# A change to a kernel

A Trainium2 kernel in Tile. Each change is traced through the code before it is run; then its result is given, and at the end why.

## The reference

~~~python
import math
import jax, jax.numpy as jnp
from jax import lax
import numpy as np
D_MODEL = 2048
BATCH = 1
SEQ = 1024
DEPTH = 1
ATT_HEADS = 8
ATT_QK_DIM = 64
ATT_V_DIM = 2 * ATT_QK_DIM
D_ATT = ATT_HEADS * ATT_V_DIM
D_ATT_QK = ATT_HEADS * 2 * ATT_QK_DIM
Q_BLOCK = 128
D_SSM = D_MODEL // 2
SSM_GROUP = 16
SSM_GROUPS = D_SSM // SSM_GROUP
SSM_STATE = 64
DT_MIN = 1e-3
DT_MAX = 1e-1
IN_SIZES = (D_ATT_QK, D_ATT_QK, D_ATT, D_ATT, D_SSM, D_SSM, D_MODEL, D_MODEL)
N_IN = sum(IN_SIZES)
RMS_EPS = 1e-6
kernel_name = "hybrid_diffattn_s5_gated_block"
def rms_norm(x, gain):
    xf = x.astype(jnp.float32)
    y = xf * lax.rsqrt(jnp.mean(xf * xf, axis=-1, keepdims=True) + RMS_EPS)
    return (y * gain.astype(jnp.float32)).astype(x.dtype)
def lambda_init_fn(layer_idx):
    return 0.8 - 0.6 * math.exp(-0.3 * layer_idx)
def diff_attention(q, k, v, lam):
    bsz, seq = q.shape[0], q.shape[1]
    n_blocks = seq // Q_BLOCK
    scale = ATT_QK_DIM ** -0.5
    q_blocks = q.reshape(bsz, n_blocks, Q_BLOCK, ATT_HEADS, 2, ATT_QK_DIM).swapaxes(0, 1)
    k_pos = jnp.arange(seq)
    def one_block(args):
        q_blk, blk = args
        s = jnp.einsum('bqhcd,bkhcd->bhcqk', q_blk, k).astype(jnp.float32) * scale
        q_pos = blk * Q_BLOCK + jnp.arange(Q_BLOCK)
        causal = k_pos[None, :] <= q_pos[:, None]
        s = jnp.where(causal, s, -jnp.inf)
        p = jax.nn.softmax(s, axis=-1)
        w = p[:, :, 0] - lam * p[:, :, 1]
        return jnp.einsum('bhqk,bkhe->bqhe', w.astype(v.dtype), v)
    out = lax.map(one_block, (q_blocks, jnp.arange(n_blocks)))
    return out.swapaxes(0, 1).reshape(bsz, seq, ATT_HEADS, ATT_V_DIM)
def s5_branch(u, lam_re, lam_im, log_dt, b_re, b_im, c_re, c_im, d_skip, w_glu, b_glu):
    f32 = jnp.float32
    bsz, seq, _ = u.shape
    uf = u.astype(f32).reshape(bsz, seq, SSM_GROUPS, SSM_GROUP)
    dt = jnp.exp(log_dt.astype(f32))[:, None]
    lr = lam_re.astype(f32)
    li = lam_im.astype(f32)
    mag = jnp.exp(lr * dt)
    ab_re = mag * jnp.cos(li * dt)
    ab_im = mag * jnp.sin(li * dt)
    nr = ab_re - 1.0
    ni = ab_im
    den = lr * lr + li * li
    coef_re = (nr * lr + ni * li) / den
    coef_im = (ni * lr - nr * li) / den
    br = b_re.astype(f32)
    bi = b_im.astype(f32)
    bb_re = coef_re[..., None] * br - coef_im[..., None] * bi
    bb_im = coef_re[..., None] * bi + coef_im[..., None] * br
    bu_re = jnp.einsum('bsgc,gpc->bsgp', uf, bb_re)
    bu_im = jnp.einsum('bsgc,gpc->bsgp', uf, bb_im)
    a_re = jnp.broadcast_to(ab_re[None, None], (1, seq, SSM_GROUPS, SSM_STATE))
    a_im = jnp.broadcast_to(ab_im[None, None], (1, seq, SSM_GROUPS, SSM_STATE))
    def combine(e1, e2):
        a1r, a1i, b1r, b1i = e1
        a2r, a2i, b2r, b2i = e2
        return (a2r * a1r - a2i * a1i,
                a2r * a1i + a2i * a1r,
                a2r * b1r - a2i * b1i + b2r,
                a2r * b1i + a2i * b1r + b2i)
    _, _, xs_re, xs_im = lax.associative_scan(combine, (a_re, a_im, bu_re, bu_im), axis=1)
    y = (jnp.einsum('bsgp,gcp->bsgc', xs_re, c_re.astype(f32))
         - jnp.einsum('bsgp,gcp->bsgc', xs_im, c_im.astype(f32)))
    y = y.reshape(bsz, seq, D_SSM) + d_skip.astype(f32) * u.astype(f32)
    y = jax.nn.gelu(y.astype(u.dtype))
    return y * jax.nn.sigmoid(y @ w_glu + b_glu)
def setup_inputs(seed: int = 0) -> dict:
    key = jax.random.key(seed)
    ks = jax.random.split(key, 24)
    f32 = jnp.float32
    L = DEPTH
    def nrm(k, shape, std):
        return jax.random.normal(k, shape, f32) * std
    n_idx = jnp.arange(SSM_STATE, dtype=f32)
    lam_re = -0.5 + nrm(ks[10], (L, SSM_GROUPS, SSM_STATE), 0.01)
    lam_im = math.pi * n_idx[None, None, :] + nrm(ks[11], (L, SSM_GROUPS, SSM_STATE), 0.01)
    log_dt = jax.random.uniform(ks[12], (L, SSM_GROUPS), f32,
                                minval=math.log(DT_MIN), maxval=math.log(DT_MAX))
    return {
        "x": jax.random.normal(ks[0], (BATCH, SEQ, D_MODEL), f32),
        "ln_gain": 1.0 + nrm(ks[1], (L, D_MODEL), 0.02),
        "w_in": nrm(ks[2], (L, D_MODEL, N_IN), D_MODEL ** -0.5),
        "q_norm_gain": 1.0 + nrm(ks[3], (L, ATT_QK_DIM), 0.02),
        "k_norm_gain": 1.0 + nrm(ks[4], (L, ATT_QK_DIM), 0.02),
        "lambda_q1": nrm(ks[5], (L, ATT_QK_DIM), 0.1),
        "lambda_k1": nrm(ks[6], (L, ATT_QK_DIM), 0.1),
        "lambda_q2": nrm(ks[7], (L, ATT_QK_DIM), 0.1),
        "lambda_k2": nrm(ks[8], (L, ATT_QK_DIM), 0.1),
        "subln_gain": 1.0 + nrm(ks[9], (L, ATT_V_DIM), 0.02),
        "ssm_lambda_re": lam_re,
        "ssm_lambda_im": lam_im,
        "ssm_log_dt": log_dt,
        "ssm_b_re": nrm(ks[13], (L, SSM_GROUPS, SSM_STATE, SSM_GROUP), (2.0 * SSM_GROUP) ** -0.5),
        "ssm_b_im": nrm(ks[14], (L, SSM_GROUPS, SSM_STATE, SSM_GROUP), (2.0 * SSM_GROUP) ** -0.5),
        "ssm_c_re": nrm(ks[15], (L, SSM_GROUPS, SSM_GROUP, SSM_STATE), (2.0 * SSM_STATE) ** -0.5),
        "ssm_c_im": nrm(ks[16], (L, SSM_GROUPS, SSM_GROUP, SSM_STATE), (2.0 * SSM_STATE) ** -0.5),
        "ssm_d": 1.0 + nrm(ks[17], (L, D_SSM), 0.1),
        "w_glu": nrm(ks[18], (L, D_SSM, D_SSM), D_SSM ** -0.5),
        "b_glu": nrm(ks[19], (L, D_SSM), 0.01),
        "w_proj_att": nrm(ks[20], (L, D_ATT, D_MODEL), D_ATT ** -0.5),
        "w_proj_ssm": nrm(ks[21], (L, D_SSM, D_MODEL), D_SSM ** -0.5),
        "w_out": nrm(ks[22], (L, D_MODEL, D_MODEL), D_MODEL ** -0.5),
    }
def reference(x, ln_gain, w_in, q_norm_gain, k_norm_gain, lambda_q1, lambda_k1, lambda_q2,
              lambda_k2, subln_gain, ssm_lambda_re, ssm_lambda_im, ssm_log_dt, ssm_b_re,
              ssm_b_im, ssm_c_re, ssm_c_im, ssm_d, w_glu, b_glu, w_proj_att, w_proj_ssm, w_out):
    bsz, seq, _ = x.shape
    splits = [int(s) for s in np.cumsum(IN_SIZES)[:-1]]
    for l in range(DEPTH):
        lam_init = lambda_init_fn(l)
        h = rms_norm(x, ln_gain[l])
        proj = h @ w_in[l]
        q, k, v, z_att, u, z_ssm, g_att, g_ssm = jnp.split(proj, splits, axis=-1)
        q = rms_norm(q.reshape(bsz, seq, ATT_HEADS, 2, ATT_QK_DIM), q_norm_gain[l])
        k = rms_norm(k.reshape(bsz, seq, ATT_HEADS, 2, ATT_QK_DIM), k_norm_gain[l])
        v = v.reshape(bsz, seq, ATT_HEADS, ATT_V_DIM)
        lam = (jnp.exp(jnp.sum(lambda_q1[l].astype(jnp.float32) * lambda_k1[l].astype(jnp.float32)))
               - jnp.exp(jnp.sum(lambda_q2[l].astype(jnp.float32) * lambda_k2[l].astype(jnp.float32)))
               + lam_init)
        attn = diff_attention(q, k, v, lam)
        attn = rms_norm(attn, subln_gain[l]) * (1.0 - lam_init)
        y_att = attn.reshape(bsz, seq, D_ATT) * jax.nn.silu(z_att)
        y_ssm = s5_branch(u, ssm_lambda_re[l], ssm_lambda_im[l], ssm_log_dt[l], ssm_b_re[l],
                          ssm_b_im[l], ssm_c_re[l], ssm_c_im[l], ssm_d[l], w_glu[l], b_glu[l])
        y_ssm = y_ssm.astype(x.dtype) * jax.nn.silu(z_ssm)
        merged = (jax.nn.sigmoid(g_att) * (y_att @ w_proj_att[l])
                  + jax.nn.sigmoid(g_ssm) * (y_ssm @ w_proj_ssm[l]))
        x = x + merged @ w_out[l]
    return x
_drawn_inputs = setup_inputs
def setup_inputs(seed=0):
    import zlib
    import numpy as np
    out = dict(_drawn_inputs(seed))
    spreads = {}
    factors = {'ln_gain': 4.846,
     'q_norm_gain': 8.0,
     'k_norm_gain': 8.0,
     'lambda_q1': 200.0,
     'lambda_q2': 3.864,
     'lambda_k2': 5.941,
     'subln_gain': 38.651,
     'ssm_lambda_re': 64.0,
     'ssm_lambda_im': 61.696,
     'ssm_log_dt': 62.12,
     'ssm_b_re': 64.0,
     'ssm_b_im': 64.0,
     'ssm_c_re': 64.0,
     'ssm_c_im': 64.0,
     'ssm_d': 4.386,
     'b_glu': 186.821}
    for name, (base, spread) in spreads.items():
        noise = np.random.default_rng([zlib.crc32(name.encode()), seed]).standard_normal(out[name].shape)
        drawn = base * np.exp(spread * noise) if base else spread * noise
        out[name] = __import__('jax').numpy.asarray(drawn.astype(out[name].dtype))
    for name, factor in factors.items():
        out[name] = (out[name] * factor).astype(out[name].dtype)
    return out
~~~

## The kernel

This version passes the check below. Parts that the changes do not touch are left out, as marked.

~~~python
import math
from contextlib import ExitStack
import concourse.bass as bass
import concourse.tile as tile
from concourse import mybir
from concourse._compat import with_exitstack
from concourse.masks import make_identity
F32 = mybir.dt.float32
F32R = mybir.dt.float32r
I32 = mybir.dt.int32
AF = mybir.ActivationFunctionType
ALU = mybir.AluOpType
AX = mybir.AxisListType
PSUM = bass.MemoryType.PSUM
DRAM = bass.MemoryType.DRAM
P = 128
S = 1024
DM = 2048
H = 8
KT = DM // P
NT = S // P
G = 64
CH = 16
NST = 64
TC = 8
NPAIR = G // 2
NP = 1
WT = 512
EPS = 1e-6
LAM_INIT = 0.8 - 0.6 * math.exp(-0.3 * 0)
NEG = -1.0e30
C_LNG = 0
C_GQ = C_LNG + KT
C_GK = C_GQ + 1
C_SUB = C_GK + 1
C_BGLU = C_SUB + 1
C_LRE = C_BGLU + 8
C_LIM = C_LRE + NPAIR
C_LDT = C_LIM + NPAIR
C_D = C_LDT + NPAIR
N_SMALL = C_D + NPAIR
@with_exitstack
def hybrid_block(ctx: ExitStack, tc: tile.TileContext, x_t, x_n, w_t, w_v, w_glu, w_pa, w_ps,
                 w_out, small, lams, ssm_bc, out, dbg=None):
    nc = tc.nc
    V, A, Q, T, D = nc.vector, nc.scalar, nc.gpsimd, nc.tensor, nc.sync
    def after(ins, other):
        tc.add_manual_dep(ins.ins, other.ins.name,
                          mybir.DependencyInfo(mybir.DependencyClass.Sync, mybir.DependencyReason.DATA),
                          reason="order of loads")
    const = ctx.enter_context(tc.tile_pool(name="const", bufs=1))
    dram = ctx.enter_context(tc.tile_pool(name="dram", bufs=1, space=DRAM))
    wpool = ctx.enter_context(tc.tile_pool(name="wpool", bufs=3))
    def split(hi, lo, src, eng=None):
        A.activation(hi, src, AF.Copy)
        (eng or V).tensor_tensor(lo, src, hi.bitcast(F32), ALU.subtract)
    def load_w(src, n):
        raw = wpool.tile([P, n, WT // n], F32, name="w_raw", tag="w_raw", bufs=2)
        D.dma_start(raw, src)
        hi = wpool.tile([P, n, WT // n], F32R, name="w_hi", tag="w_hi")
        lo = wpool.tile([P, n, WT // n], F32R, name="w_lo", tag="w_lo")
        split(hi, lo, raw)
        return hi, lo
    def newton_rsqrt(pool, y, v, n):
        s = pool.tile(list(v.shape), F32, name=n + "_s", tag=n + "_s", bufs=1)
        yi = y.bitcast(I32)
        V.tensor_scalar(yi, v.bitcast(I32), 1, None, ALU.arith_shift_right)
        V.tensor_scalar(yi, yi, -1.0, float(0x5F3759DF), ALU.mult, ALU.add)
        for _ in range(4):
            V.tensor_tensor(s, y, y, ALU.mult)
            V.tensor_tensor(s, s, v, ALU.mult)
            V.tensor_scalar(s, s, -0.5, 1.5, ALU.mult, ALU.add)
            V.tensor_tensor(y, y, s, ALU.mult)
    def exact_exp(pool, out_, x, n):
        sh = list(x.shape)
        xc = pool.tile(sh, F32, name=n + "xc")
        kf = pool.tile(sh, F32, name=n + "kf")
        r = pool.tile(sh, F32, name=n + "r")
        p = pool.tile(sh, F32, name=n + "p")
        ki = pool.tile(sh, I32, name=n + "ki")
# ... lines 81 to 96 left out
    def exact_sincos(pool, sn, cs, th, n):
        sh = list(th.shape)
        def new(m):
            return pool.tile(sh, F32, name=n + m)
# ... lines 101 to 141 left out
    def cmul(eng, ore, oim, are, aim, bre, bim, t1, t2):
        eng.tensor_tensor(t1, are, bre, ALU.mult)
        eng.tensor_tensor(t2, aim, bim, ALU.mult)
        eng.tensor_tensor(ore, t1, t2, ALU.subtract)
        eng.tensor_tensor(t1, are, bim, ALU.mult)
        eng.tensor_tensor(t2, aim, bre, ALU.mult)
        eng.tensor_tensor(oim, t1, t2, ALU.add)
    sm = const.tile([P, N_SMALL], F32, name="sm")
    ident = const.tile([P, P], F32, name="ident")
    idr = const.tile([P, P], F32R, name="idr")
    maskr = const.tile([P, P], F32R, name="maskr")
    ones2 = const.tile([P, 2], F32, name="ones2")
    blk2 = const.tile([P, 2], F32, name="blk2")
    gqk = const.tile([P, 1], F32, name="gqk")
    sub8 = const.tile([P, 1], F32, name="sub8")
    nlam = const.tile([P, 1], F32, name="nlam")
    rstd = const.tile([P, NT], F32, name="rstd")
    qkss = const.tile([P, 32, NT], F32, name="qkss")
    d_k = dram.tile([H, P, S], F32, name="d_k")
    d_qs = [dram.tile([H, P, S], F32, name=f"d_q{i}") for i in range(2)]
    d_ks = [dram.tile([H, P, S], F32, name=f"d_k{i}") for i in range(2)]
    d_vs = [dram.tile([S, 1024], F32, name=f"d_v{i}") for i in range(2)]
    d_za = dram.tile([H, P, S], F32, name="d_za")
    d_zs = dram.tile([8, P, S], F32, name="d_zs")
    d_ga = dram.tile([KT, P, S], F32, name="d_ga")
    d_gs = dram.tile([KT, P, S], F32, name="d_gs")
    d_yg = dram.tile([8, P, S], F32, name="d_yg")
    d_ys = dram.tile([8, P, S], F32, name="d_ys")
    d_ps = dram.tile([KT, P, S], F32, name="d_ps")
    d_o = dram.tile([H, P, S], F32, name="d_o")
    d_row = dram.tile([1, S], F32, name="d_row")
    d_rk = dram.tile([16, S], F32, name="d_rk")
    d_f = dram.tile([H, S], F32, name="d_f")
    d_kz = dram.tile([NPAIR, 32, 256], F32, name="d_kz")
    D.dma_start(sm, small)
    make_identity(nc, ident)
    V.memset(ones2, 1.0)
    V.memset(blk2, 0.0)
    V.memset(blk2[0:64, 0:1], 1.0)
    V.memset(blk2[64:128, 1:2], 1.0)
    with tc.tile_pool(name="mk", bufs=1) as mk:
        maskt = mk.tile([P, P], F32, name="maskt")
        V.memset(maskt, 0.0)
        Q.affine_select(out=maskt, in_=maskt, compare_op=ALU.is_ge, fill=NEG, base=0,
                        pattern=[[-1, P]], channel_multiplier=1)
        V.tensor_copy(maskr, maskt)
        V.tensor_copy(idr, ident)
    V.tensor_tensor(gqk, sm[:, C_GQ:C_GQ + 1], sm[:, C_GK:C_GK + 1], ALU.mult)
    V.tensor_scalar(gqk, gqk, 0.125, None, ALU.mult)
    V.tensor_scalar(sub8, sm[:, C_SUB:C_SUB + 1], 1.0 - LAM_INIT, None, ALU.mult)
    def act_half(pool, loader):
        ah = [pool.tile([P, 512], F32R, name="ah", tag=f"ah{k}") for k in range(8)]
        al = [pool.tile([P, 512], F32R, name="al", tag=f"al{k}") for k in range(8)]
        for k in range(8):
            loader(k, ah[k], al[k])
        return ah, al
    def proj_half(src, a, ps):
        ah, al = a
        for k in range(8):
            if k % 4 == 0:
                wh, wl = load_w(src[:, k:k + 4], 4)
            for n, (w, b) in enumerate(((wh, ah), (wh, al), (wl, ah))):
                T.matmul(ps, lhsT=w[:, k % 4], rhs=b[k], start=(k == 0 and n == 0), stop=(k == 7 and n == 2))
        return ps
    def glu_half(t, act, psum, tag, ev, tags):
        tk = slice(t * 512, (t + 1) * 512)
        def ld(k, hi, lo):
            r = ev.tile([P, 512], F32, name="r", tag=tags[0])
            D.dma_start(r, d_yg[k, :, tk])
            split(hi, lo, r)
        a = act_half(act, ld)
        for ct in range(8):
            ps = proj_half(w_glu[ct], a, psum.tile([P, 512], F32, name="pg", tag=tag))
            sg = ev.tile([P, 512], F32, name="sg", tag=tags[1])
            A.activation(sg, ps, AF.Sigmoid, bias=sm[:, C_BGLU + ct:C_BGLU + ct + 1])
            r = ev.tile([P, 512], F32, name="r", tag=tags[0])
            D.dma_start(r, d_yg[ct, :, tk])
            z = ev.tile([P, 512], F32, name="z", tag=tags[2])
            D.dma_start(z, d_zs[ct, :, tk])
            Q.tensor_tensor(r, r, sg, ALU.mult)
            Q.tensor_tensor(r, r, z, ALU.mult)
            D.dma_start(d_ys[ct, :, tk], r)
    with ExitStack() as pa_ctx:
        hpool = pa_ctx.enter_context(tc.tile_pool(name="hpool", bufs=1))
        hh = [hpool.tile([P, S], F32R, name=f"hh{k}") for k in range(KT)]
        hl = [hpool.tile([P, S], F32R, name=f"hl{k}") for k in range(KT)]
        rbc = hpool.tile([P, S], F32, name="rbc")
        ssm_ctx = ExitStack()
        par = ssm_ctx.enter_context(tc.tile_pool(name="par", bufs=1, side="right"))
        acc = pa_ctx.enter_context(tc.tile_pool(name="acc", bufs=4, space=PSUM))
        sps = pa_ctx.enter_context(tc.tile_pool(name="sps", bufs=1, space=PSUM))
        first = load_w(w_t[8, :, 0:4], 4)
        pw = par.tile([P, 2, NPAIR, 9], F32, name="pw")
        coef = par.tile([P, 2, NPAIR], F32, name="coef")
        r8 = par.tile([P, NPAIR], F32, name="r8")
        elo = par.tile([P, 2, NPAIR, 16], F32, name="elo")
        ehi = par.tile([P, 2, NPAIR, 8], F32, name="ehi")
        idc = par.tile([32, CH], F32, name="idc")
        bd = par.tile([P, NP, 2, 32], F32, name="bd")
        cbh = par.tile([P, NP, 2, 256], F32R, name="cbh")
        cbl = par.tile([P, NP, 2, 256], F32R, name="cbl")
        sst = par.tile([P, 2, NP, P], F32, name="sst")
        stg = pa_ctx.enter_context(tc.tile_pool(name="stg", bufs=2))
        with tc.tile_pool(name="pro", bufs=1) as pro:
            for k in range(KT):
                xr = pro.tile([P, S], F32, name="xr", tag="xr", bufs=4)
# ... lines 248 to 251 left out
            s2 = pro.tile([P, 2, NT], F32, name="s2")
            ss = pro.tile([P, NT], F32, name="ss")
            for t in range(NT):
                for i in range(2):
                    xn = pro.tile([P, S], F32, name="xn", tag="xr", bufs=4)
# ... lines 257 to 261 left out
            rt = sps.tile([NT, P], F32, name="rt", tag="tr", bufs=2)
            T.transpose(rt, rstd, ident)
            rts = pro.tile([NT, P], F32, name="rts")
# ... lines 265 to 267 left out
        def params():
            with tc.tile_pool(name="pro2", bufs=1, side="right") as pro:
                params_(pro)
        def params_(pro):
            lm = pro.tile([P, 4, 64], F32, name="lm")
            D.dma_start(lm, lams.to_broadcast([P, 4, 64]))
            lp = pro.tile([P, 2, 64], F32, name="lp")
            V.tensor_tensor(lp, lm[:, 0:2], lm[:, 2:4], ALU.mult)
            ls = pro.tile([P, 2], F32, name="ls")
            V.tensor_reduce(ls, lp, AX.X, ALU.add)
            le = pro.tile([P, 2], F32, name="le")
# ... lines 279 to 281 left out
            def new(n):
                return pro.tile([P, NPAIR], F32, name=n)
# ... lines 284 to 296 left out
            pt1 = pro.tile([P, NPAIR, 8], F32, name="pt1")
            pt2 = pro.tile([P, NPAIR, 8], F32, name="pt2")
# ... lines 299 to 348 left out
            zz = pro.tile([P, 1, P], F32, name="zz")
# ... lines 350 to 352 left out
        def proj_t(src, pre=None):
            ps = [acc.tile([P, 512], F32, name="acc", tag="acc") for _ in range(2)]
            for k4 in range(0, KT, 4):
                wh, wl = pre if pre is not None and k4 == 0 else load_w(src[:, k4:k4 + 4], 4)
                for j in range(4):
                    k = k4 + j
                    for n, (w, a) in enumerate(((wh, hh), (wh, hl), (wl, hh))):
                        for t in range(2):
                            T.matmul(ps[t], lhsT=w[:, j], rhs=a[k][:, t * 512:(t + 1) * 512],
                                     start=(k == 0 and n == 0), stop=(k == KT - 1 and n == 2))
            return ps
        def ssm_tile(ct, ut):
            unat = sp.tile([P, 8, TC, CH], F32, name="unat", tag="b1")
            utv = ut.rearrange("p (c j) -> p j c", j=TC)
            for b in range(2):
                tp = sps.tile([P, 4, P], F32, name="tp", tag="tr", bufs=2)
                for j in range(4):
                    T.transpose(tp[:, j], utv[:, TC - 1 - (4 * b + j)], ident)
                A.activation(unat[:, :, 4 * b:4 * b + 4, :].rearrange("p g j c -> p j g c"),
                             tp.rearrange("p j (g c) -> p j g c", c=CH), AF.Copy)
            ynat = sp.tile([P, TC, 8, CH], F32, name="ynat", tag="b2")
            for q in range(4):
                ssm_unit(ct, q, unat, ynat)
            yt = sp.tile([P, P, TC], F32, name="yt", tag="b1")
            for b in range(2):
                tp = sps.tile([P, 4, P], F32, name="tp", tag="tr", bufs=2)
                for j in range(4):
                    T.transpose(tp[:, j], ynat[:, 4 * b + j].rearrange("p g c -> p (g c)"), ident)
                A.activation(yt[:, :, 4 * b:4 * b + 4].rearrange("p c j -> p j c"), tp, AF.Copy)
            D.dma_start(d_yg[ct], yt.rearrange("p c j -> p (c j)"))
        def ssm_unit(ct, q, unat, ynat):
            p0 = ct * 4 + q
            pr = slice(p0, p0 + NP)
            tp = sps.tile([P, 2, P], F32, name="tp", tag="tr", bufs=2)
            for g in range(2):
                T.transpose(tp[:, g], unat[:, 2 * q + g].rearrange("p j c -> p (j c)"), ident)
            uh = sp.tile([P, 2, P], F32R, name="uh")
            ul = sp.tile([P, 2, P], F32R, name="ul")
            split(uh, ul, tp)
            bc = sp.tile([P, NP, 4, CH], F32, name="bc")
            D.dma_start(bc, ssm_bc[:, pr])
            bb = sp.tile([P, 2, NP, CH], F32, name="bb")
            s1 = sp.tile([P, NP, 9, CH], F32, name="s1")
            s2 = sp.tile([P, NP, 9, CH], F32, name="s2")
            cf = [coef[:, i, pr].unsqueeze(2).to_broadcast([P, NP, CH]) for i in range(2)]
            cmul(Q, bb[:, 0], bb[:, 1], bc[:, :, 0], bc[:, :, 1], cf[0], cf[1], s1[:, :, 0], s2[:, :, 0])
            bp = sp.tile([P, 2, NP, TC, CH], F32, name="bp", tag="bp")
# ... lines 400 to 402 left out
            ca = sp.tile([P, 2, NP, 9, CH], F32, name="ca")
# ... lines 404 to 420 left out
            tp = sps.tile([P, NP, 2, 2, 64], F32, name="tp", tag="tr", bufs=2)
# ... lines 422 to 424 left out
            bh = sp.tile([P, 2, P], F32R, name="bh")
            bl = sp.tile([P, 2, P], F32R, name="bl")
            tpf = tp.rearrange("p r g i n -> p (r g) (i n)")
            split(bh, bl, tpf)
            gp = sps.tile([32, NP, P], F32, name="gp", tag="v")
# ... lines 430 to 433 left out
            gs = sp.tile([32, NP, P], F32, name="gs", tag="f1")
# ... lines 435 to 439 left out
            kr = sp.tile([P, 2, P], F32, name="kr", tag="bp")
# ... lines 441 to 444 left out
            kh = sp.tile([P, 2, P], F32R, name="kh")
            kl = sp.tile([P, 2, P], F32R, name="kl")
            split(kh, kl, kr, Q)
            vp = sps.tile([P, NP, 2, P], F32, name="vp", tag="v")
# ... lines 449 to 453 left out
            vs = sp.tile([P, 2, NP, P], F32, name="vs")
# ... lines 455 to 462 left out
            ex = sp.tile([P, 2, NP, 8, 16], F32, name="ex")
            eh = [ehi[:, i, pr].unsqueeze(3).to_broadcast([P, NP, 8, 16]) for i in range(2)]
            el = [elo[:, i, pr].unsqueeze(2).to_broadcast([P, NP, 8, 16]) for i in range(2)]
            e1 = sp.tile([P, NP, 8, 16], F32, name="e1", tag="s1")
            e2 = sp.tile([P, NP, 8, 16], F32, name="e2", tag="s2")
# ... lines 468 to 470 left out
            f1 = sp.tile([P, NP, P], F32, name="f1", tag="f1")
            f2 = sp.tile([P, NP, P], F32, name="f2")
            ro = sp.tile([P, 2, NP, P], F32, name="ro")
# ... lines 474 to 490 left out
            sh = sp.tile([P, 2, NP, P], F32R, name="sh")
            sl = sp.tile([P, 2, NP, P], F32R, name="sl")
            split(sh, sl, sst, Q)
            yp = sps.tile([P, NP, 256], F32, name="yp", tag="y")
            for r in range(NP):
                for i in range(2):
                    for m, (s, c) in enumerate(((sh, cbh), (sh, cbl), (sl, cbh))):
                        T.matmul(yp[:, r], lhsT=s[:, i, r], rhs=c[:, r, i],
                                 start=(i == 0 and m == 0), stop=False, skip_group_check=True)
                for g2 in range(2):
                    g = 2 * r + g2
                    for m, (u, k) in enumerate(((uh, kh), (uh, kl), (ul, kh))):
                        T.matmul(yp[:, r, g2 * P:(g2 + 1) * P], lhsT=u[:, g], rhs=k[:, g],
                                 start=False, stop=(m == 2), skip_group_check=True)
            ypf = yp.rearrange("p r n -> p (r n)")
            w1 = sp.tile([P, 256], F32, name="w1", tag="ro")
# ... lines 507 to 513 left out
        rq = const.tile([P, 32, NT], F32, name="rq")
        nrq = const.tile([P, 16, NT], F32, name="nrq")
        def qk_norms():
            r2 = stg.tile([P, 1, NT], F32, name="r2")
            V.tensor_tensor(r2[:, 0], rstd, rstd, ALU.mult)
            V.tensor_scalar(qkss, qkss, 1.0 / 64, None, ALU.mult)
            V.tensor_tensor(qkss, qkss, r2.to_broadcast([P, 32, NT]), ALU.mult)
            V.tensor_scalar(qkss, qkss, EPS, None, ALU.add)
            newton_rsqrt(stg, rq, qkss, "rq")
            r3 = stg.tile([P, 1, NT], F32, name="r3")
            V.tensor_copy(r3[:, 0], rstd)
            V.tensor_tensor(rq, rq, r3.to_broadcast([P, 32, NT]), ALU.mult)
            rkp = sps.tile([P, P], F32, name="rkp", tag="tr", bufs=2)
            T.transpose(rkp, rq[:, 16:32].rearrange("p a t -> p (a t)"), ident)
            rks = stg.tile([P, P], F32, name="rks", bufs=1)
            V.tensor_copy(rks, rkp)
            D.dma_start(d_rk.rearrange("a (t p) -> (a t) p", p=P), rks)
            V.tensor_scalar(nrq, rq[:, 0:16], -1.0, None, ALU.mult)
        def norms(src, col, t):
            sq = stg.tile([P, 512], F32, name="sq", tag="sq")
            A.activation(sq, src, AF.Square)
            sp_ = sps.tile([P, 4, 2], F32, name="ssq_", tag="tr", bufs=2)
            for j in range(4):
                T.matmul(sp_[:, j], lhsT=sq[:, j * P:(j + 1) * P], rhs=blk2, start=True, stop=True)
            V.tensor_copy(qkss[:, col:col + 2, 4 * t:4 * t + 4], sp_.rearrange("p j c -> p c j"))
        def store2(dst, hi, lo):
            for d_, s_ in zip(dst, (hi, lo)):
                D.dma_start(d_, s_.bitcast(F32))
        def split_tiles():
            return (stg.tile([P, 512], F32R, name="sh_", tag="sh_"),
                    stg.tile([P, 512], F32R, name="sl_", tag="sl_", bufs=1))
        def evac_q(ps, h):
            for t in range(2):
                tk = slice(t * 512, (t + 1) * 512)
                hi, lo = split_tiles()
                A.activation(hi, ps[t], AF.Copy, scale=gqk)
                V.scalar_tensor_tensor(lo, ps[t], gqk, hi.bitcast(F32), ALU.mult, ALU.subtract)
                store2([d[h, :, tk] for d in d_qs], hi, lo)
                norms(ps[t], 2 * h, t)
        def evac_k(ps, h):
            for t in range(2):
                st = stg.tile([P, 512], F32, name="st", tag="st")
                A.activation(st, ps[t], AF.Copy)
                D.dma_start(d_k[h, :, t * 512:(t + 1) * 512], st)
                norms(ps[t], 16 + 2 * h, t)
        def norm_k(h):
            for t in range(2):
                tk = slice(t * 512, (t + 1) * 512)
                st = stg.tile([P, 512], F32, name="st", tag="st")
                D.dma_start(st, d_k[h, :, tk])
                rb = stg.tile([P, 512], F32, name="rb", tag="sq")
                for c in range(2):
                    D.dma_start(rb[64 * c:64 * c + 64], d_rk[2 * h + c:2 * h + c + 1, tk].to_broadcast([64, 512]))
                V.tensor_tensor(st, st, rb, ALU.mult)
                hi, lo = split_tiles()
                split(hi, lo, st)
                store2([d[h, :, tk] for d in d_ks], hi, lo)
        def evac_gate(ps, dst, silu):
            for t in range(2):
                st = stg.tile([P, 512], F32, name="st", tag="st")
                sg = stg.tile([P, 512], F32, name="sg", tag="sq")
                V.tensor_tensor(st, ps[t], rbc[:, t * 512:(t + 1) * 512], ALU.mult)
                A.activation(sg, st, AF.Sigmoid)
                if silu:
                    Q.tensor_tensor(st, st, sg, ALU.mult)
                    D.dma_start(dst[:, t * 512:(t + 1) * 512], st)
                else:
                    D.dma_start(dst[:, t * 512:(t + 1) * 512], sg)
        def do_u(ct):
            ps = proj_t(w_t[ct], None)
            ut = sp.tile([P, S], F32, name="ut", tag="b2")
            for t in range(2):
                V.tensor_tensor(ut[:, t * 512:(t + 1) * 512], ps[t], rbc[:, t * 512:(t + 1) * 512], ALU.mult)
            return ut
        rest = []
        for i in range(8):
            rest += [("q", i), ("k", i)]
        rest += [("nk", 0)]
        for i in range(8):
            rest += [("za", i), ("zs", i), ("ga", 2 * i), ("ga", 2 * i + 1),
                     ("gs", 2 * i), ("gs", 2 * i + 1)]
        def do_rest(todo, pre=None):
            for kind, i in todo:
                if kind == "q":
                    evac_q(proj_t(w_t[8 + i], pre), i)
                    pre = None
                elif kind == "k":
                    evac_k(proj_t(w_t[16 + i]), i)
                elif kind == "nk":
                    qk_norms()
                    for h in range(H):
                        norm_k(h)
                elif kind == "za":
                    evac_gate(proj_t(w_t[24 + i]), d_za[i], True)
                elif kind == "zs":
                    evac_gate(proj_t(w_t[32 + i]), d_zs[i], True)
                elif kind == "ga":
                    evac_gate(proj_t(w_t[40 + i]), d_ga[i], False)
                else:
                    evac_gate(proj_t(w_t[56 + i]), d_gs[i], False)
        def do_v(vst):
            for cb in range(2):
                for th in range(2):
                    ps = [acc.tile([P, 512], F32, name="acc", tag="acc") for _ in range(4)]
                    for k in range(KT):
                        wh, wl = load_w(w_v[cb, :, k:k + 1], 1)
                        for t in range(4):
                            tt = slice((4 * th + t) * P, (4 * th + t + 1) * P)
                            for n, (a, w) in enumerate(((hh, wh), (hh, wl), (hl, wh))):
                                T.matmul(ps[t], lhsT=a[k][:, tt], rhs=w[:, 0],
                                         start=(k == 0 and n == 0), stop=(k == KT - 1 and n == 2))
                    for t in range(4):
                        tt = 4 * th + t
                        hi, lo = (vst.tile([P, 512], F32R, name=n, tag=n) for n in ("vsh", "vsl"))
                        A.activation(hi, ps[t], AF.Copy, scale=rstd[:, tt:tt + 1])
                        V.scalar_tensor_tensor(lo, ps[t], rstd[:, tt:tt + 1], hi.bitcast(F32), ALU.mult, ALU.subtract)
                        store2([d[tt * P:(tt + 1) * P, cb * 512:(cb + 1) * 512] for d in d_vs], hi, lo)
        do_rest(rest[:3], first)
        params()
        sp = ssm_ctx.enter_context(tc.tile_pool(name="sp", bufs=1, side="right"))
        do_rest(rest[3:17])
        rest = rest[17:]
        per = 6
        for ct in range(8):
            ut = do_u(ct)
            ssm_tile(ct, ut)
            do_rest(rest[:per])
            rest = rest[per:]
        ssm_ctx.close()
        with tc.tile_pool(name="vst", bufs=4, side="right") as vst:
            do_v(vst)
        act = ctx.enter_context(tc.tile_pool(name="act", bufs=1, side="right"))
        do_rest(rest)
        glu_half(0, act, acc, "acc", stg, ("st", "sq", "sh_"))
    sums = const.tile([P, H, NT, 2], F32, name="sums")
    ssq = const.tile([P, H, NT], F32, name="ssq")
    ev = ctx.enter_context(tc.tile_pool(name="ev", bufs=2, side="right"))
    with ExitStack() as at:
        kq = at.enter_context(tc.tile_pool(name="kq", bufs=2))
        pp = at.enter_context(tc.tile_pool(name="pp", bufs=2))
        tiny = at.enter_context(tc.tile_pool(name="tiny", bufs=6))
        ssp = at.enter_context(tc.tile_pool(name="ssp", bufs=2, space=PSUM))
        tps = at.enter_context(tc.tile_pool(name="tps", bufs=1, space=PSUM))
        ac2 = at.enter_context(tc.tile_pool(name="ac2", bufs=1, space=PSUM))
        marks = {}
        def head(h):
            def load(dst, src):
                ins = D.dma_start(dst.bitcast(F32), src)
                if h == 1:
                    after(ins, marks["exp0"])
            qs, kh, kl = [], [], []
            for c in range(2):
                rows = slice(64 * c, 64 * c + 64)
                q_, k1, k2 = (kq.tile([P, S], F32R, name=n, tag=f"{n}{c}") for n in ("qs", "kh", "kl"))
                for e in range(2):
                    load(q_[64 * e:64 * e + 64], d_qs[e][h, rows])
                    load(k1[64 * e:64 * e + 64], d_ks[0][h, rows])
                    load(k2[64 * e:64 * e + 64], d_ks[1][h, rows])
                qs.append(q_)
                kh.append(k1)
                kl.append(k2)
            vh, vl = (kq.tile([P, NT, P], F32R, name=n, tag=n) for n in ("vh", "vl"))
            for v_, d_ in zip((vh, vl), d_vs):
                load(v_, d_[:, h * P:(h + 1) * P].rearrange("(t p) c -> p t c", p=P))
            for qb in range(2):
                nk = 4 * qb + 4
                wth = pp.tile([P, nk, 512], F32R, name="wth", tag=f"wth{qb}", bufs=1)
                wtl = pp.tile([P, nk, 512], F32R, name="wtl", tag=f"wtl{qb}", bufs=1)
                for t in range(4):
# ... lines 683 to 685 left out
                    for c in range(2):
                        sps_ = ssp.tile([P, S], F32, name="s", tag="s")
# ... lines 688 to 695 left out
                        mx = tiny.tile([P, 1], F32, name="mx", tag="mx")
                        V.tensor_reduce(mx, sps_[:, 0:w], AX.X, ALU.max)
                        V.tensor_tensor(mx, mx, nrq[:, 2 * h + c, tt:tt + 1], ALU.mult)
                        pe = pp.tile([P, S], F32, name="pe", tag=f"pe{c}")
                        if c == 0:
                            su = tiny.tile([P, 2], F32, name="su", tag="su")
# ... lines 702 to 707 left out
                    rr = tiny.tile([P, 1], F32, name="rr", tag="rr")
                    V.scalar_tensor_tensor(rr, rs[:, 1:2], su[:, 0:1], nlam, ALU.mult, ALU.mult)
                    V.scalar_tensor_tensor(pc[0][:, 0:w], pc[1][:, 0:w], rr, pc[0][:, 0:w], ALU.mult, ALU.add)
                    for j0 in range(0, tt + 1, 4):
                        n = min(4, tt + 1 - j0)
                        tp = tps.tile([P, 4, P], F32, name="tp", tag="tp", bufs=2)
# ... lines 714 to 717 left out
                op = tps.tile([P, 512], F32, name="op", tag="op")
                for j in range(nk):
                    q0 = max(0, j - 4 * qb) * P
                    for m, (v_, w_) in enumerate(((vh, wth), (vh, wtl), (vl, wth))):
                        T.matmul(op[:, q0:], lhsT=v_[:, j], rhs=w_[:, j, q0:],
                                 start=(j == 0 and m == 0), stop=(j == nk - 1 and m == 2),
                                 skip_group_check=True)
                os_ = pp.tile([P, 512], F32, name="os", tag="os")
                A.activation(os_, op, AF.Copy)
                D.dma_start(d_o[h, :, qb * 512:(qb + 1) * 512], os_)
                sq = pp.tile([P, 512], F32, name="osq", tag="osq")
                A.activation(sq, op, AF.Square)
                sm_ = tps.tile([P, 4, 2], F32, name="osm", tag="tp", bufs=2)
                for t in range(4):
                    T.matmul(sm_[:, t], lhsT=sq[:, t * P:(t + 1) * P], rhs=ones2, start=True, stop=True)
                V.tensor_copy(ssq[:, h, 4 * qb:4 * qb + 4], sm_[:, :, 0])
        for h in range(H):
            head(h)
        fr = tiny.tile([P, H, NT], F32, name="fr", tag="fr", bufs=1)
        V.tensor_scalar(ssq, ssq, 1.0 / P, None, ALU.mult)
        V.tensor_tensor(ssq, ssq, sums[:, :, :, 0], ALU.mult)
        V.tensor_tensor(ssq, ssq, sums[:, :, :, 0], ALU.mult)
        V.tensor_scalar(ssq, ssq, EPS, None, ALU.add)
        newton_rsqrt(tiny, fr, ssq, "fr")
        V.tensor_tensor(fr, fr, sums[:, :, :, 0], ALU.mult)
        fp = tps.tile([64, P], F32, name="fp", tag="tp", bufs=2)
        T.transpose(fp, fr.rearrange("p h t -> p (h t)"), ident)
        fs = tiny.tile([64, P], F32, name="fs", tag="fs", bufs=1)
        V.tensor_copy(fs, fp)
        D.dma_start(d_f.rearrange("h (t p) -> (h t) p", p=P), fs)
        glu_half(1, act, ac2, "pc", ev, ("r", "sg", "z"))
        for t in range(2):
            tk = slice(t * 512, (t + 1) * 512)
            def ld(k, hi, lo):
                r = ev.tile([P, 512], F32, name="r", tag="r")
                ins = D.dma_start(r, d_ys[k, :, tk])
                if t == 1 and k == 0:
                    after(ins, marks["exp7"])
                split(hi, lo, r)
            a = act_half(act, ld)
            for ct in range(KT):
                ps = proj_half(w_ps[ct], a, ac2.tile([P, 512], F32, name="pc", tag="pc"))
                z = ev.tile([P, 512], F32, name="z", tag="z")
                D.dma_start(z, d_gs[ct, :, tk])
                V.tensor_tensor(z, z, ps, ALU.mult)
                D.dma_start(d_ps[ct, :, tk], z)
    mg = ctx.enter_context(tc.tile_pool(name="mg", bufs=1))
    po = ctx.enter_context(tc.tile_pool(name="po", bufs=6, space=PSUM))
    ac3 = ctx.enter_context(tc.tile_pool(name="ac3", bufs=2, space=PSUM))
    halves = []
    for t in range(2):
        tk = slice(t * 512, (t + 1) * 512)
        def ld(k, hi, lo):
            r = ev.tile([P, 512], F32, name="r", tag="r")
            D.dma_start(r, d_o[k, :, tk])
            f = ev.tile([P, 512], F32, name="f", tag="sg")
            D.dma_start(f, d_f[k:k + 1, tk].to_broadcast([P, 512]))
            z = ev.tile([P, 512], F32, name="z", tag="z")
            D.dma_start(z, d_za[k, :, tk])
            V.scalar_tensor_tensor(r, r, sub8, f, ALU.mult, ALU.mult)
            V.tensor_tensor(r, r, z, ALU.mult)
            split(hi, lo, r)
        halves.append(act_half(mg if t == 0 else act, ld))
    for t in range(2):
        tk = slice(t * 512, (t + 1) * 512)
        mh, ml = [], []
        for ct in range(KT):
            ps = proj_half(w_pa[ct], halves[t], ac3.tile([P, 512], F32, name="pc", tag="pc"))
            z = ev.tile([P, 512], F32, name="z", tag="z")
            D.dma_start(z, d_ga[ct, :, tk])
            r = ev.tile([P, 512], F32, name="r", tag="r")
            D.dma_start(r, d_ps[ct, :, tk])
            V.tensor_tensor(z, z, ps, ALU.mult)
            V.tensor_tensor(r, r, z, ALU.add)
            mh.append(mg.tile([P, 512], F32R, name="mh", tag=f"mh{ct}"))
            ml.append(mg.tile([P, 512], F32R, name="ml", tag=f"ml{ct}"))
            split(mh[ct], ml[ct], r)
        for cb in range(4):
            ps = [po.tile([P, 512], F32, name="o", tag="o") for _ in range(4)]
            for k in range(KT):
                wh, wl = load_w(w_out[cb, :, k:k + 1], 1)
                for i in range(4):
                    tt = slice(i * P, (i + 1) * P)
                    for n, (a, w) in enumerate(((mh, wh), (mh, wl), (ml, wh))):
                        T.matmul(ps[i], lhsT=a[k][:, tt], rhs=w[:, 0],
                                 start=(k == 0 and n == 0), stop=(k == KT - 1 and n == 2))
            for i in range(4):
                tt = slice((4 * t + i) * P, (4 * t + i + 1) * P)
                r = ev.tile([P, 512], F32, name="r", tag="r")
                D.dma_start(r, x_n[tt, cb * 512:(cb + 1) * 512])
# ... lines 808 to 815 left out
    def rep(a):
        return np.concatenate([a, a], axis=0)
# ... lines 818 to 824 left out
    def tiles(m):
        k, n = m.shape
        return m.reshape(k // P, P, n // P, P).transpose(2, 1, 0, 3)
    def wide(m):
        k, n = m.shape
        return m.reshape(k // P, P, n // 512, 512).transpose(2, 1, 0, 3)
# ... lines 831 to 834 left out
    d["w_ps"] = tiles(f["w_proj_ssm"][0])
    d["w_out"] = wide(f["w_out"][0])
    def pairs(a):
        a = a.reshape((NPAIR, 2, NST) + a.shape[2:])
        a = np.moveaxis(a, 0, 2)
        return a.reshape((P,) + a.shape[2:])
# ... lines 841 to 853 left out
_INS = ["x_t", "x_n", "w_t", "w_v", "w_glu", "w_pa", "w_ps", "w_out", "small", "lams", "ssm_bc"]
def kernel(**inputs):
# ... lines 856 to 861 left out
    for name in _INS:
        a = _np.ascontiguousarray(laid[name])
        arrays[f"in_{name}_dram"] = a
        args.append(nc.dram_tensor(f"in_{name}_dram", a.shape, mybir.dt.from_np(a.dtype), kind="ExternalInput").ap())
    args.append(nc.dram_tensor("out_0_dram", (S, DM), F32, kind="ExternalOutput").ap())
# ... lines 867 to 871 left out
~~~

## The check

Each version is built for the chip and then run in the instruction-level simulator with its race detector on. The run must end, and the outputs must be finite and agree with the reference within bounds. A version can fail by a data race, a semaphore race, a deadlock, NaN or inf, wrong values, a read of memory that it has not written, or a refusal by the build. The simulator fills memory that was never written with NaN and refuses most reads of bytes that still belong to an earlier tile. Tile gives a tile its slot at its first write; tiles of one tag take their slots in the order in which the code first writes them, while other ready work may be reordered; a deadlock over slots is found when the kernel is built. The race detector takes semaphore waits and drains, with what follows from them, as order. Queue order serves between TensorE's matmuls and transposes, except in the row-tile case below; on another engine it does not order a compute instruction's write after an earlier compute instruction's read, whatever the distance. It also counts as data races, when nothing orders them, two engines on one PSUM bank and 32-partition quadrant, reads included; two matmuls from different row tiles of one tiling mode into one bank and quadrant; and two Pool instructions in which different Q7 cores both read or both write the same 16 partitions, the cores being counted from each operand's start partition. A wait on an engine's compute instruction covers its earlier compute instructions. Most reads of SBUF or PSUM bytes last written under another tensor's name are refused, padding included.

## Change 1, to the kernel above

~~~diff
--- before.py
+++ after.py
@@ -151,12 +151,11 @@
     idr = const.tile([P, P], F32R, name="idr")
     maskr = const.tile([P, P], F32R, name="maskr")
     ones2 = const.tile([P, 2], F32, name="ones2")
-    blk2 = const.tile([P, 2], F32, name="blk2")
+    sel = const.tile([P, 160], F32R, name="sel")
     gqk = const.tile([P, 1], F32, name="gqk")
     sub8 = const.tile([P, 1], F32, name="sub8")
     nlam = const.tile([P, 1], F32, name="nlam")
     rstd = const.tile([P, NT], F32, name="rstd")
-    qkss = const.tile([P, 32, NT], F32, name="qkss")
     d_k = dram.tile([H, P, S], F32, name="d_k")
     d_qs = [dram.tile([H, P, S], F32, name=f"d_q{i}") for i in range(2)]
     d_ks = [dram.tile([H, P, S], F32, name=f"d_k{i}") for i in range(2)]
@@ -176,9 +175,9 @@
     D.dma_start(sm, small)
     make_identity(nc, ident)
     V.memset(ones2, 1.0)
-    V.memset(blk2, 0.0)
-    V.memset(blk2[0:64, 0:1], 1.0)
-    V.memset(blk2[64:128, 1:2], 1.0)
+    V.memset(sel.bitcast(F32), 0.0)
+    V.memset(sel[0:64, 32:33].bitcast(F32), 1.0)
+    V.memset(sel[64:128, 33:34].bitcast(F32), 1.0)
     with tc.tile_pool(name="mk", bufs=1) as mk:
         maskt = mk.tile([P, P], F32, name="maskt")
         V.memset(maskt, 0.0)
@@ -218,8 +217,8 @@
             D.dma_start(r, d_yg[ct, :, tk])
             z = ev.tile([P, 512], F32, name="z", tag=tags[2])
             D.dma_start(z, d_zs[ct, :, tk])
-            Q.tensor_tensor(r, r, sg, ALU.mult)
-            Q.tensor_tensor(r, r, z, ALU.mult)
+            V.tensor_tensor(r, r, sg, ALU.mult)
+            V.tensor_tensor(r, r, z, ALU.mult)
             D.dma_start(d_ys[ct, :, tk], r)
     with ExitStack() as pa_ctx:
         hpool = pa_ctx.enter_context(tc.tile_pool(name="hpool", bufs=1))
@@ -511,31 +510,33 @@
             V.tensor_tensor(ynat[:, :, 2 * q:2 * q + 2, :].rearrange("p j g c -> p g j c"),
                             w1.rearrange("p (g j c) -> p g j c", g=2, c=CH),
                             yp.rearrange("p r (g j c) -> p (r g) j c", g=2, c=CH), ALU.mult)
-        rq = const.tile([P, 32, NT], F32, name="rq")
+        rq = const.tile([P, 16, NT], F32, name="rq")
         nrq = const.tile([P, 16, NT], F32, name="nrq")
+        nps = [sps.tile([P, 512], F32, name=f"nps{t}", tag=("v", "y")[t]) for t in range(2)]
         def qk_norms():
-            r2 = stg.tile([P, 1, NT], F32, name="r2")
-            V.tensor_tensor(r2[:, 0], rstd, rstd, ALU.mult)
-            V.tensor_scalar(qkss, qkss, 1.0 / 64, None, ALU.mult)
-            V.tensor_tensor(qkss, qkss, r2.to_broadcast([P, 32, NT]), ALU.mult)
-            V.tensor_scalar(qkss, qkss, EPS, None, ALU.add)
-            newton_rsqrt(stg, rq, qkss, "rq")
-            r3 = stg.tile([P, 1, NT], F32, name="r3")
-            V.tensor_copy(r3[:, 0], rstd)
-            V.tensor_tensor(rq, rq, r3.to_broadcast([P, 32, NT]), ALU.mult)
-            rkp = sps.tile([P, P], F32, name="rkp", tag="tr", bufs=2)
-            T.transpose(rkp, rq[:, 16:32].rearrange("p a t -> p (a t)"), ident)
-            rks = stg.tile([P, P], F32, name="rks", bufs=1)
-            V.tensor_copy(rks, rkp)
-            D.dma_start(d_rk.rearrange("a (t p) -> (a t) p", p=P), rks)
-            V.tensor_scalar(nrq, rq[:, 0:16], -1.0, None, ALU.mult)
-        def norms(src, col, t):
+            for t in range(2):
+                rb = rbc[0:32, t * 512:(t + 1) * 512]
+                v = stg.tile([32, 512], F32, name="nv", tag="st")
+                y = stg.tile([32, 512], F32, name="ny", tag="sq")
+                V.scalar_tensor_tensor(v, nps[t][0:32], 1.0 / 64, rb, ALU.mult, ALU.mult)
+                V.tensor_tensor(v, v, rb, ALU.mult)
+                V.tensor_scalar(v, v, EPS, None, ALU.add)
+                newton_rsqrt(stg, y, v, "nr")
+                V.tensor_tensor(y, y, rb, ALU.mult)
+                D.dma_start(d_rk[:, t * 512:(t + 1) * 512], y[16:32])
+                tp = sps.tile([P, 4, 32], F32, name="rqp", tag="tr", bufs=2)
+                for j in range(4):
+                    T.transpose(tp[:, j], y[:, j * P:(j + 1) * P], ident[0:32, 0:32])
+                V.tensor_copy(rq[:, :, 4 * t:4 * t + 4].rearrange("p a t -> p t a"), tp[:, :, 0:16])
+            V.tensor_scalar(nrq, rq, -1.0, None, ALU.mult)
+        def norms(src, row, t):
             sq = stg.tile([P, 512], F32, name="sq", tag="sq")
             A.activation(sq, src, AF.Square)
-            sp_ = sps.tile([P, 4, 2], F32, name="ssq_", tag="tr", bufs=2)
-            for j in range(4):
-                T.matmul(sp_[:, j], lhsT=sq[:, j * P:(j + 1) * P], rhs=blk2, start=True, stop=True)
-            V.tensor_copy(qkss[:, col:col + 2, 4 * t:4 * t + 4], sp_.rearrange("p j c -> p c j"))
+            hi, lo = split_tiles()
+            split(hi, lo, sq)
+            for n, m in enumerate((hi, lo)):
+                T.matmul(nps[t], lhsT=sel[:, 32 - row:160 - row], rhs=m,
+                         start=(row == 0 and n == 0), stop=(row == 30 and n == 1), skip_group_check=True)
         def store2(dst, hi, lo):
             for d_, s_ in zip(dst, (hi, lo)):
                 D.dma_start(d_, s_.bitcast(F32))
@@ -589,9 +590,8 @@
         for i in range(8):
             rest += [("q", i), ("k", i)]
         rest += [("nk", 0)]
-        for i in range(8):
-            rest += [("za", i), ("zs", i), ("ga", 2 * i), ("ga", 2 * i + 1),
-                     ("gs", 2 * i), ("gs", 2 * i + 1)]
+        rest += [("zs", i) for i in range(8)] + [("za", i) for i in range(8)]
+        rest += [("gs", i) for i in range(KT)] + [("ga", i) for i in range(KT)]
         def do_rest(todo, pre=None):
             for kind, i in todo:
                 if kind == "q":
@@ -633,7 +633,7 @@
         sp = ssm_ctx.enter_context(tc.tile_pool(name="sp", bufs=1, side="right"))
         do_rest(rest[3:17])
         rest = rest[17:]
-        per = 6
+        per = 5
         for ct in range(8):
             ut = do_u(ct)
             ssm_tile(ct, ut)
@@ -643,11 +643,25 @@
         with tc.tile_pool(name="vst", bufs=4, side="right") as vst:
             do_v(vst)
         act = ctx.enter_context(tc.tile_pool(name="act", bufs=1, side="right"))
+        glu_half(0, act, acc, "acc", stg, ("st", "sq", "sh_"))
         do_rest(rest)
-        glu_half(0, act, acc, "acc", stg, ("st", "sq", "sh_"))
+        glu_half(1, act, acc, "acc", stg, ("st", "sq", "sh_"))
     sums = const.tile([P, H, NT, 2], F32, name="sums")
     ssq = const.tile([P, H, NT], F32, name="ssq")
     ev = ctx.enter_context(tc.tile_pool(name="ev", bufs=2, side="right"))
+    def ps_half(t, psum):
+        tk = slice(t * 512, (t + 1) * 512)
+        def ld(k, hi, lo):
+            r = ev.tile([P, 512], F32, name="r", tag="r")
+            D.dma_start(r, d_ys[k, :, tk])
+            split(hi, lo, r)
+        a = act_half(act, ld)
+        for ct in range(KT):
+            ps = proj_half(w_ps[ct], a, psum.tile([P, 512], F32, name="pc", tag="pc"))
+            z = ev.tile([P, 512], F32, name="z", tag="z")
+            D.dma_start(z, d_gs[ct, :, tk])
+            V.tensor_tensor(z, z, ps, ALU.mult)
+            D.dma_start(d_ps[ct, :, tk], z)
     with ExitStack() as at:
         kq = at.enter_context(tc.tile_pool(name="kq", bufs=2))
         pp = at.enter_context(tc.tile_pool(name="pp", bufs=2))
@@ -745,39 +759,27 @@
         fs = tiny.tile([64, P], F32, name="fs", tag="fs", bufs=1)
         V.tensor_copy(fs, fp)
         D.dma_start(d_f.rearrange("h (t p) -> (h t) p", p=P), fs)
-        glu_half(1, act, ac2, "pc", ev, ("r", "sg", "z"))
-        for t in range(2):
-            tk = slice(t * 512, (t + 1) * 512)
-            def ld(k, hi, lo):
-                r = ev.tile([P, 512], F32, name="r", tag="r")
-                ins = D.dma_start(r, d_ys[k, :, tk])
-                if t == 1 and k == 0:
-                    after(ins, marks["exp7"])
-                split(hi, lo, r)
-            a = act_half(act, ld)
-            for ct in range(KT):
-                ps = proj_half(w_ps[ct], a, ac2.tile([P, 512], F32, name="pc", tag="pc"))
-                z = ev.tile([P, 512], F32, name="z", tag="z")
-                D.dma_start(z, d_gs[ct, :, tk])
-                V.tensor_tensor(z, z, ps, ALU.mult)
-                D.dma_start(d_ps[ct, :, tk], z)
+        ps_half(0, ac2)
     mg = ctx.enter_context(tc.tile_pool(name="mg", bufs=1))
     po = ctx.enter_context(tc.tile_pool(name="po", bufs=6, space=PSUM))
     ac3 = ctx.enter_context(tc.tile_pool(name="ac3", bufs=2, space=PSUM))
-    halves = []
-    for t in range(2):
+    prp = ctx.enter_context(tc.tile_pool(name="prp", bufs=3))
+    def pa_inputs(t, pool):
         tk = slice(t * 512, (t + 1) * 512)
         def ld(k, hi, lo):
-            r = ev.tile([P, 512], F32, name="r", tag="r")
+            r = prp.tile([P, 512], F32, name="pr", tag="pr")
             D.dma_start(r, d_o[k, :, tk])
-            f = ev.tile([P, 512], F32, name="f", tag="sg")
+            z = prp.tile([P, 512], F32, name="pz", tag="pz")
+            D.dma_start(z, d_za[k, :, tk])
+            f = prp.tile([P, 512], F32, name="pf", tag="pf")
             D.dma_start(f, d_f[k:k + 1, tk].to_broadcast([P, 512]))
-            z = ev.tile([P, 512], F32, name="z", tag="z")
-            D.dma_start(z, d_za[k, :, tk])
             V.scalar_tensor_tensor(r, r, sub8, f, ALU.mult, ALU.mult)
             V.tensor_tensor(r, r, z, ALU.mult)
             split(hi, lo, r)
-        halves.append(act_half(mg if t == 0 else act, ld))
+        return act_half(pool, ld)
+    halves = [pa_inputs(0, mg)]
+    ps_half(1, ac3)
+    halves.append(pa_inputs(1, act))
     for t in range(2):
         tk = slice(t * 512, (t + 1) * 512)
         mh, ml = [], []
~~~

### Trace

1. The diff in order.
   - `blk2` and `qkss` go; `sel` [128,160] F32R arrives, zeroed and given two strips of ones through `bitcast(F32)`.
   - `glu_half`: two multiplies move from `Q` to `V`, in place on `r`.
   - `rq` shrinks to [128,16,8]; `nps[0]`, `nps[1]` are [128,512] PSUM tiles under sps tags "v" and "y".
   - `qk_norms` is rewritten on [32,512] tiles (tags "st", "sq", "nr_s", "tr"). `norms` squares, splits and matmuls into `nps[t]`.
   - `rest` is reordered to zs, za, gs, ga, and `per` goes from 6 to 5.
   - `glu_half(0)` moves before the last `do_rest`; `glu_half(1)` moves into the first phase with `acc`/`stg`.
   - `ps_half` replaces the inline loop: half 0 on `ac2`, half 1 on `ac3`.
   - `pa_inputs` uses a new pool `prp` (bufs=3, tags "pr", "pz", "pf").

2. `sel` window. `lhsT=sel[:, 32 - row:160 - row]` is always 128 wide. Row 0 reads columns 32:160, row 14 reads 18:146, row 30 reads 2:130, all inside 160. Column 32 (ones on partitions 0..63) lands at output row 32-(32-row)=row, and column 33 at row+1. Callers pass `2 * h` (0..14) and `16 + 2 * h` (16..30). The 16 calls per half therefore fill rows 0..31 once each and add zero to the other rows.

3. Is `sel` legal as an F32R operand when filled by a memset of its F32 view? The bytes are written under the tensor `sel`, fully zeroed before the strips, and 0.0 and 1.0 need no rounding. In the passing code `load` fills F32R tiles through `dst.bitcast(F32)` and feeds them to matmuls, but that writer is a DMA. A builder rule about a compute writer of F32R inputs is not visible in the printed lines, and the Trainium skill does not say. It stays a small residual risk, without a finding.

4. Accumulation flags. `start=(row == 0 and n == 0)` fires for ("q",0), first in `rest`, once for t=0 and once for t=1. The next call is ("k",0), row 16, start false. The last is ("k",7), row 30, whose n=1 carries stop. Does any other `start` hit those banks in between? The projections write `acc` banks and the transposes "tr". The Trainium skill's PSUM page states that a first-flag matmul clears bits only over its own 2 KiB bank and the quadrants it writes. The first matmul has 128 columns, so all four quadrants are cleared and then set, and later matmuls add. The long-open group is not disturbed by the printed lines.

5. Do `nps` slots collide with other users of "v" and "y" (bufs=1)? First writes come in `do_rest(rest[:3], first)`. Then `params()`, then `do_rest(rest[3:17])`. Index 16 of `rest` is ("nk",0), so `qk_norms` reads both before any `ssm_unit`. `gp` (tag "v") and `yp` (tag "y") come after and wait for the release. A use of "v" or "y" in `params_` between q1 and k1 could lock if a later access of `nps` depended on it, and parts of `params_` are left out; the printed part uses no sps tag. The bank count stays acc 4 + tr 2 + v 1 + y 1 = 8, and 512 fp32 fill exactly one bank.

6. Slots of `stg` in `norms`. In `evac_q`, `split_tiles` takes sh_ and sl_ (bufs=1); `store2` reads them; then `norms` takes sq, sh_ and sl_ again. The second sl_ waits for the first one's store DMA, which depends on nothing later. `norms` for t=1 waits for the matmuls of t=0, already issuable. The `sq` slot is freed after the split. No cycle forms.

7. `qk_norms`, t=0. `V.scalar_tensor_tensor(v, nps[t][0:32], 1.0 / 64, rb, ...)` has one PSUM input and one SBUF input, both starting at partition 0. v = ssq/64·rstd, then ·rstd, then +EPS, then rsqrt into `y`, then `y`·rstd. The old code formed the same per-token quantity from `rstd` columns; `rbc` is rstd along the free axis, as `evac_gate` uses it. `newton_rsqrt` writes all of `y` through its I32 view before reading it, and its `s` has shape [32,512], matching `v`.

8. `D.dma_start(d_rk[:, ...], y[16:32])` moves 16 rows by 512; row 16+2h+c goes to d_rk row 2h+c, the row `norm_k` reads. The read follows through the DRAM tile's tracked dependency.

9. Transposes. `y[:, j*P:(j+1)*P]` is [32,128], the identity is [32,32] and the output is `tp[:, j]` [128,32]. The four share row tile 0, so queue order serves within the bank. `tp[:, :, 0:16]` is [128,4,16], and the target `rq[:, :, 4t:4t+4]` rearranged is [128,4,16]: token tile 4t+j, column a=2h+c. Both trips fill all 8 tiles before `nrq = -rq`. `head` prints `nrq[:, 2 * h + c, tt]`, index at most 15. Its left-out lines are not guessed at; k scaling is already in `d_ks`.

10. Precision of the sums: `sq` is split into `hi` and `lo`, both multiplied by exact ones, so both parts of each square reach PSUM. Nothing is lost beyond the split used throughout the kernel.

11. Gate order. 8+8+16+16=48 items. Eight trips of 5 consume 40: zs 0..7, za 0..7, gs 0..15, ga 0..7. The first trip does zs 0..4, the second zs 5..7 and za 0..1, the last ga 3..7. Does `glu_half(0)` read unwritten `d_zs`? All of zs is done by the second trip, and `d_yg[ct]` is written by `ssm_tile` for ct 0..7 earlier. The remaining 8 ga items follow and are read only at the end through `d_ga`.

12. `glu_half(1, act, acc, "acc", stg, ...)` reuses `ah0..ah7` (bufs=1) after the first half's matmuls, which do not depend on it. The tags st, sq, sh_ are taken in the same order as in half 0. `V` in place of `Q` reads SBUF tiles produced by A and DMA, so Tile supplies the waits; the Pool pair disappears.

13. Removed dependency: `after(ins, marks["exp7"])` only delayed one load. Half 1 of `ps_half` now comes after the `at` block, and `marks` is still used by h==1. `d_ys` is fully written in the first phase for both halves.

14. The tail. `pa_inputs(0, mg)` takes ah/al in `mg`; `ps_half(1, ac3)` takes act tiles; `pa_inputs(1, act)` rewrites act after those matmuls. Could the act rewrite wait on something behind it? Its release needs only the 16 `proj_half` calls, whose outputs drain through ev "z" and ac3 "pc" (bufs=2). `halves[0]` stays in `mg` untouched. `d_ps` for both halves is written before the loop that reads it; `d_f` and `d_o` are written in `at`. po 6 + ac3 2 = 8 banks.

15. Space. First phase: const loses 32+1024+512 and gains 640; `stg` loses about 1664 bytes and gains 2048. The net is about 0.5 KiB less. Tail: mg 96, wpool 16, act 32, ev at most about 16, prp 18 and const about 5 KiB, some 183 of about 208 KiB.

16. Weighing. No certain fault was met. The riskiest new access is the long accumulation in `nps` under tags shared with `gp` and `yp`; it is closed by ("nk",0) being index 16 in `do_rest(rest[3:17])`, ahead of the first `ssm_unit`. The remaining doubts are the memset of `sel` through a bitcast, and unseen lines. The forecast is a pass.

Verdict before the run: it passes the check (chance of passing: 80 in 100).

### Result

The version passed the check.

## Why change 1 passed

A near version produced NaN or inf:

~~~text
NonfiniteError: d_zs_81 has 65536 nan elements, 100%
~~~

From that version to this one:

~~~diff
--- before.py
+++ after.py
@@ -591,7 +591,6 @@
             rest += [("q", i), ("k", i)]
         rest += [("nk", 0)]
-        for i in range(8):
-            rest += [("za", i), ("zs", i), ("ga", 2 * i), ("ga", 2 * i + 1),
-                     ("gs", 2 * i), ("gs", 2 * i + 1)]
+        rest += [("zs", i) for i in range(8)] + [("za", i) for i in range(8)]
+        rest += [("gs", i) for i in range(KT)] + [("ga", i) for i in range(KT)]
         def do_rest(todo, pre=None):
             for kind, i in todo:
~~~

The easiest break is moving `glu_half(0, act, acc, "acc", stg, ("st", "sq", "sh_"))` ahead of the last `do_rest(rest)` while `per` is 5. That call loads `d_zs[ct, :, tk]` for all eight `ct`, so every zs gate must already be stored.

After `rest = rest[17:]` there are 48 items, and the eight trips consume 40. With `rest += [("zs", i) for i in range(8)] + ...` in front, the zs items are indices 0 to 7 and are done in the first two trips; only ("ga", 8) to ("ga", 15) remain.

The near version kept six items per `i`. Forty items cover `i` = 0 to 5 and then za 6, zs 6, ga 12 and ga 13. ("zs", 7) would be among the eight left, after `glu_half(0)`. The load of `d_zs[7, :, 0:512]` then met memory not yet written: 128 × 512 = 65536 elements, exactly the message's count at 100%, for `d_zs_81`. That the slice is `ct` 7 is likely, since the message prints no index.

The rule comes from the check's text: memory never written holds NaN. By the code's order the load precedes the store, so a dependency could only hold the store back. The earlier kernel was protected by `per = 6`: its eight trips consumed all 48 items, and the last `do_rest(rest)`, also placed before `glu_half(0)`, had nothing left to do.

The trace in hindsight. Step 11 decided it: it counted 48 items and 40 consumed, placed all of zs by the second trip, and asked whether `glu_half(0)` reads unwritten `d_zs`. The near run confirms that hazard. 

Step 16 ranked the `nps` accumulation as the riskiest access, while the near run shows the gate order as one that breaks.

The pass settles, for the build and simulator, the doubt in step 3 about the memset of `sel` through `bitcast(F32)`, and the doubt in step 5 about left-out lines of `params_` using "v" or "y". Steps 9 and 15 also left unseen lines or approximate terms open; the result agrees with them. Chip behaviour was not run.

To carry over. When a consumer that reads all slices of a DRAM tile is moved ahead of the remainder of a chunked work list, count which items the earlier chunks complete and check that every slice it reads is among them.
